# A change to a kernel

A Trainium2 kernel in raw Bass. Each change is traced through the code before it is run; then its result is given, and at the end why.

## The inputs

From the reference program:

~~~python
D_MODEL = 2048
BATCH = 1
SEQ = 256
DEPTH = 1
CHUNK = 64
N_MEM = 256
N_BRANCH = 3
D_CONV = D_MODEL // 2
CONV_WIDTH = 31
ATTN_HEAD_DIM = 64
D_ATTN = D_MODEL // 2
N_ATTN_HEADS = D_ATTN // ATTN_HEAD_DIM
LEFT_CHUNKS = 8
BAND = LEFT_CHUNKS + 1
MAX_REL = 256
N_MEM_HEADS = 4
D_MEM = D_MODEL // 2
MEM_HEAD_DIM = D_MEM // N_MEM_HEADS
D_FF = ((8 * D_MODEL // 3 + 255) // 256) * 256
FFN_CONV_WIDTH = 3
D_IN = 2 * D_CONV + 3 * D_ATTN + D_MEM + N_BRANCH * D_MODEL
SPLITS = (2 * D_CONV, 2 * D_CONV + 3 * D_ATTN, 2 * D_CONV + 3 * D_ATTN + D_MEM)
EPS = 1e-6
NEG_INF = -1e30
HEAD_DIM = 64
N_MIXERS = 4
HEADS_PER_MIXER = 8
GROUP_WIDTH = HEADS_PER_MIXER * HEAD_DIM
MIX_WIDTH = N_MIXERS * GROUP_WIDTH
N_HEADS_TOTAL = N_MIXERS * HEADS_PER_MIXER
SCALE = HEAD_DIM ** -0.5
REL_BUCKETS = 32
REL_MAX_DIST = 2048
DILATED_CONFIGS = ((128, 1), (512, 4), (2048, 16))
SWA_WINDOW = 128
SWA_KV_HEADS = 2
MOBA_BLOCK = 256
MOBA_TOPK = 3
NSA_KV_HEADS = 2
NSA_CMP_BLOCK = 32
def setup_inputs(seed=0):
    out = dict(first_inputs(seed))
    for name, value in second_inputs(seed + 1).items():
        if name != "x":
            out[name + "_2"] = value
    return out
def setup_inputs(seed=0):
    import zlib
    import numpy as np
    out = dict(_drawn_inputs(seed))
    spreads = {}
    factors = {'mem_norm_g': 7.987,
     'gate_b': 2.787,
     'conv_b': 2.804,
     'conv_ln_b': 5.496,
     'rel_bias': 4.691,
     'ffn_conv_b': 2.709,
     'norm1_g_2': 8.0,
     'norm2_g_2': 3.362,
     'nsa_pe_k_2': 8.0,
     'nsa_cmp_w1_k_2': 2.932,
     'nsa_cmp_w2_k_2': 2.779,
     'sinks_2': 64.0,
     'mix_norm_g_2': 8.0,
     'final_g_2': 7.968}
    for name, (base, spread) in spreads.items():
        noise = np.random.default_rng([zlib.crc32(name.encode()), seed]).standard_normal(out[name].shape)
        drawn = base * np.exp(spread * noise) if base else spread * noise
        out[name] = __import__('jax').numpy.asarray(drawn.astype(out[name].dtype))
    for name, factor in factors.items():
        out[name] = (out[name] * factor).astype(out[name].dtype)
    return out
~~~

## The kernel

This version passes the check below. Parts that the changes do not touch are left out, as marked.

~~~python
from contextlib import ExitStack, contextmanager
import numpy as np
import concourse.bass as bass
from concourse import mybir
F32 = mybir.dt.float32
F32R = mybir.dt.float32r
U32 = mybir.dt.uint32
ALU = mybir.AluOpType
ACT = mybir.ActivationFunctionType
AX = mybir.AxisListType
P = 128
S = 256
D = 2048
DC = D // P
# ... lines 15 to 21 left out
NE = 16
EPS = 1e-6
# ... lines 24 to 201 left out
NORMS = [("mem", 16), ("x", 16), ("lnmean", 8), ("lnvar", 8), ("ffn", 16), ("final", 16),
         ("norm1", 16), ("mixb", 4), ("mixd", 4), ("mixa", 4), ("mixc", 4), ("norm2", 16), ("final2", 16)]
NORM_AT = {n: k for k, (n, _) in enumerate(NORMS)}
FAST = ["ffn", "norm1", "norm2"]
PRE_AT, _at = {}, 0
for _name, _n in NORMS:
    PRE_AT[_name] = _at
    _at += 0 if _name in ["mem", "lnmean", "final"] + FAST else _n
RUN = ["mem", "x", "ffn", "final", "norm2", "final2"]
GROUPS = {n: 3 if n in RUN else 0 if n in ("lnmean", "norm1") else k // 4 for n, k in NORMS}
SQ_AT, _at = {}, 0
for _name, _ in NORMS:
    SQ_AT[_name] = _at
    _at += GROUPS[_name]
ROOTS = ["mem", "x", "lnvar", "ffn", "norm1", "final", "mixb", "mixd", "mixa", "mixc", "norm2", "final2"]
ROOT_AT = {n: k for k, n in enumerate(ROOTS)}
SPLITS = [("mem", 16), ("x", 16), ("oa", 8), ("om", 8), ("cv", 8), ("merged", 16), ("ffn", 16),
          ("norm1", 16), ("mixb", 4), ("mixd", 4), ("mixa", 4), ("mixc", 4), ("norm2", 16)]
SPLIT_AT, _at = {}, 0
for _name, _n in SPLITS:
    SPLIT_AT[_name] = (_at, _n)
    _at += _n
def split_end(name):
# ... lines 225 to 231 stand in the diff
          cmpmask_d, tab_d, sinks_d, rbias_d, router_d, gd_d, w2_d, pe_d, grp_d, tri_d, out, fbias_d):
    with ExitStack() as ctx:
        def sb(name, shape, dt=F32):
            return ctx.enter_context(nc.sbuf_tensor(name, shape, dt))
# ... lines 236 to 252 left out
        ones = sb("ones", [P, P])
        ident = sb("ident", [P, P])
        small = sb("small", [P, 912])
        rstd = sb("rstd", [P, S])
# ... lines 257 to 266 left out
        psS = psY[:, 0:2, :]
        psP = psY[:, 2, :]
        psO = psY[:, 3, :]
        psN = psO[:, 0:S]
        psF = psY[:, 2, 0:S]
        psM = psO[:, S:2 * S]
# ... lines 273 to 275 left out
        L = {n: sem(f"loaded_{n}") for n in
             ("par", "par_mem", "mem0", "mem1", "mem2", "mem3", "x", "x_again", "ident", "tables", "sinks", "cmp", "gd", "router", "crow")}
        names = ["ones_set", "squares_ready", "sums_part", "variance_ready", "std_ready", "normed_ready",
                 "act_hi_ready", "act_lo_ready", "scores_ready", "max_ready", "exp_ready", "recip_ready",
                 "probs_ready", "probs_transposed", "probs_copied", "pv_ready", "head_out", "centered",
                 "conv_in", "conv_done", "dve_step", "merged_ready", "taps_done",
# ... lines 282 to 288 stand in the diff
                 "gate_lower", "gate_whole", "up_lower", "scattered", "scatter_added", "output_stored", "final_ready", "masks_set", "c_act",
                 "mean_sums", "lanes_added", "ffn_lower", "ffn_y", "gates_half", "lower_copied", "lower_pairs", "gated_product", "gate_done", "glu_done", "wo_added", "pool_step", "last_squares", "gain_squares", "gain_lanes",
                 "gain_last_squares", "gain_sums", "rstd_ready", "normed_pairs", "tail_chunk",
                 "carried", "pre_ready", "rstd_columns", "rstd_columns_copied", "conv_lane", "centred_lane", "first_hi", "first_lo"]
        W = {n: sem(n) for n in names}
# ... lines 294 to 302 left out
        def chunks(a, n):
            return pool[:, a:a + n, :]
        def flat(a, n):
            return pool[:, a:a + n, :].rearrange("p c s -> p (c s)")
        X, MEMX, KM, VM = 0, 16, 32, 40
        QM, Q, CV = 48, 56, 64
        K, V = 16, 24
        SQ = 64
# ... lines 311 to 313 left out
        B0, B1, B2 = 0, 16, 32
        H = 32
        ADA, CROW = (0, 8, 62), 52
        US, YS, HF = 20, 25, 48
# ... lines 318 to 334 stand in the diff
        def one(name, src, c):
            return cv[:, c, :] if name in ("cv", "lnvar") else pool[:, src + c, :]
        us = flat(US, 5)[:, 0:4 * (S + 2)].rearrange("p (c s) -> p c s", c=4)
        _cols = [0]
# ... lines 339 to 350 left out
        aff = col(2 * NE)
        w8, m8, g8 = col(8), col(16), col(16)
        score, emask, picked = col(2 * NE), col(2 * NE), col(2 * NE)
        pair, gi2, one_hot, gid, best = col(8), col(2), col(8), col(4), col(4)
        cw, cw_big, cw_sum, in_group, rank8, rank, key = col(8), col(8), col(2), col(8), col(8), col(2), col(6)
        cs = col(12)
        rcol = col(2)
# ... lines 358 to 363 left out
        def _(sp):
# ... lines 365 to 393 left out
            for g in range(4):
                sp.dma_start(chunks(MEMX + 4 * g, 4), mem_d[:, 4 * g:4 * g + 4, :]).then_inc(L[f"mem{g}"], 16)
# ... lines 396 to 437 left out
            sp.wait_ge(W["group_ids"], 1)
# ... lines 439 to 463 left out
            for p in range(8):
                sp.wait_ge(W["final_ready"], p + 1)
                sp.dma_start(out[:, 2 * p:2 * p + 2, :], chunks(PRE + 2 * p, 2)).then_inc(W["output_stored"], 16)
            sp.wait_ge(W["output_stored"], 128)
        @block.scalar
        def _(act):
            def split(t):
# ... lines 471 to 474 left out
                nc.scalar.activation(w_hi[:, t.k % SPL, :], raw[:, t.k % RAW, :], ACT.Copy).then_inc(hi_done, 1)
# ... lines 476 to 517 left out
            def square(name, g, src, sq=SQ):
                at = SQ_AT[name] + g
                wait(act, W["sums_part"], at - 1)
                nc.scalar.activation(chunks(sq + 4 * (at % 2), 4), (cv[:, 4 * g:4 * g + 4, :] if name == "lnvar" else chunks(src + 4 * g, 4)),
                                     ACT.Square).then_inc(W["squares_ready"], 1)
            def group_squares(name, g, src, sq):
                if g == 0:
                    wait(act, W["sums_part"], SQ_AT[name])
                if g == 2:
                    act.wait_ge(W["lanes_added"], 3 * RUN.index(name) + 1)
                nc.scalar.activation(chunks(sq + 4 * (g % 2), 4), chunks(src + 4 * g, 4), ACT.Square)\
                    .then_inc(W["squares_ready"], 1)
            def last_square(name, c, src, sq):
                if c == 0:
                    act.wait_ge(W["lanes_added"], 3 * RUN.index(name) + 2)
                nc.scalar.activation(pool[:, sq + 4 + c, :], pool[:, src + 12 + c, :], ACT.Square)\
                    .then_inc(W["last_squares"], 1)
            def gain_square(g, c):
                if c == 0 and g > 1:
                    act.wait_ge(W["gain_lanes"], g - 1)
                ins = nc.scalar.activation(pool[:, GAIN_SQ + 4 * (g % 2) + c, :], pool[:, H + 4 * g + c, :], ACT.Square,
                                           scale=pc("final_norm_g", 4 * g + c))
                if g == 3:
                    ins.then_inc(W["gain_last_squares"], 1)
# ... lines 542 to 551 stand in the diff
                    nc.scalar.activation(a_hi[:, c:c + 2, :], chunks(src + c, 2), ACT.Copy).then_inc(W["act_hi_ready"], 2)
            def hi_shifted(name, src, bias, part=range(DC)):
                for c in part:
                    pair_waits(name, c)
                    nc.scalar.activation(a_hi[:, c, :], pool[:, src + c, :], ACT.Identity, bias=bias[:, c:c + 1])\
                        .then_inc(W["act_hi_ready"], 1)
            def std(name):
                act.wait_ge(W["variance_ready"], NORM_AT[name] + 1)
                nc.scalar.activation(var[:, :], var[:, :], ACT.Sqrt).then_inc(W["std_ready"], 1)
            def hi(name, src, dst, bias=None, pre=None, part=None):
                for c in range(SPLIT_AT[name][1]) if part is None else part:
                    if pre:
                        act.wait_ge(W["normed_ready"], PRE_AT[pre] + c + 1)
                    nc.scalar.activation(a_hi[:, dst + c, :], one(name, src, c), ACT.Identity,
                                         bias=zero if bias is None else bias[:, c:c + 1])\
                        .then_inc(W["act_hi_ready"], 1)
            def attend(units, at, scratch, ticks=None):
                n = len(units)
                for u in range(n + 3) if ticks is None else ticks:
# ... lines 571 to 579 left out
                    if u < n:
                        unit, slot = units[u], (at + u) % 2
                        act.wait_ge(W["max_ready"], at + u + 1)
                        for qt in range(2):
# ... lines 584 to 589 left out
                            if unit["kind"] == "sink":
                                h = unit["head"]
                                last = nc.scalar.activation(esink[:, j:j + 1], nmx[:, j:j + 1], ACT.Exp,
                                                            bias=sinks[:, h:h + 1])
# ... lines 594 to 613 left out
            act.dma_start(ident[:, :], ident_d).then_inc(L["ident"], 16)
            split(Tile(2))
            for k in range(HC):
# ... lines 617 to 620 left out
                if k == 1:
                    act.dma_start(chunks(X, DC), x_d).then_inc(L["x"], 16)
# ... lines 623 to 654 left out
            for n in range(2 * HC):
# ... lines 656 to 660 left out
                nc.scalar.activation(pool[:, GLU + n % 4, :], lower_sums(t), ACT.Copy).then_inc(W["lower_copied"], 1)
# ... lines 662 to 666 left out
            def gate_sigmoid(n):
                t = Tile(BASE["gates"] + n)
                act.wait_ge(emptied["D"], t.emptied("D"))
                nc.scalar.activation(pool[:, gate_slot(n), :], pool[:, gate_slot(n), :], ACT.Sigmoid,
                                     bias=pc("gate_b", n)).then_inc(W["gate_done"], 1)
            act.wait_ge(W["conv_in"], 2 + HC)
            for n in range(3 * DC):
# ... lines 674 to 680 left out
                nc.scalar.activation(pool[:, gate_slot(n), :], lower_sums(t), ACT.Copy).then_inc(W["lower_copied"], 1)
# ... lines 682 to 705 left out
            for k in range(HC):
                lower_pair("ym", k)
                if k == 1:
                    std("lnvar")
                    for c in range(HC):
                        act.wait_ge(W["normed_ready"], PRE_AT["lnvar"] + c + 1)
                        nc.scalar.activation(cv[:, c, :], cv[:, c, :], ACT.Silu,
                                             bias=pc("ln_b", c)).then_inc(W["cv_silu"], 1)
# ... lines 714 to 728 left out
            for k in range(DC):
# ... lines 730 to 735 left out
                nc.scalar.activation(pool[:, PRE + k, :], pool[:, H + k, :], ACT.Identity, bias=zero,
                                     scale=pc("ffn_norm_g", k)).then_inc(W["pre_ready"], 1)
# ... lines 738 to 740 left out
            def up_lower(t, k, g, half):
                act.wait_ge(W["pairs_read"], 4 * g + (2 * half + k // 2 + 1))
                act.wait_ge(used, (t + k).count())
                nc.scalar.activation(us[:, k, 2:2 + S], psT[:, (t + k).k % 2, S:2 * S], ACT.Copy).then_inc(W["ffn_lower"], 1)
            def up_last_tap(t, k, g, half):
                f = 8 * g + (4 * half + k)
                act.wait_ge(emptied["D"], (t + k).emptied("D"))
                nc.scalar.activation(pool[:, YS + k, :], us[:, k, 2:2 + S], ACT.Identity, scale=pc("fconv_w", 2 * 88 + f),
                                     bias=pc("fconv_b", f)).then_inc(W["ffn_y"], 1)
# ... lines 750 to 752 left out
            def hidden_hi(t, g):
                act.wait_ge(W["pairs_read"], 4 * g + 6)
                act.wait_ge(used, t.count())
                nc.scalar.activation(h_hi[:, :, :], chunks(HF, 4), ACT.Copy).then_inc(W["hidden_hi"], 1)
            def ffn_groups():
# ... lines 758 to 793 left out
                nc.scalar.activation(h_hi[:, 3, :], pool[:, HF + 3, :], ACT.Copy).then_inc(W["hidden_hi"], 1)
# ... lines 795 to 818 left out
            act.wait_ge(W["variance_ready"], NORM_AT["norm1"] + 1)
            nc.scalar.activation(pool[:, VAR2, :], pool[:, VAR2, :], ACT.Sqrt, bias=zero, scale=1.0 / D)\
                .then_inc(W["std_ready"], 1)
# ... lines 822 to 830 left out
            nc.scalar.activation(hflat[:, 0:384], flat(GDRAW, 2)[:, 0:384], ACT.Copy).then_inc(W["gd_hi"], 1)
            def mix_squares(m):
                name = "mix" + m
                act.wait_ge(W["sums_part"], SQ_AT[name])
# ... lines 835 to 837 left out
            def mix_hi(m):
# ... lines 839 to 841 left out
                for c in range(4):
                    act.wait_ge(W["normed_ready"], PRE_AT[name] + c + 1)
                    dst = h_hi[:, c, :] if m == "b" else a_hi[:, 4 * "dac".index(m) + c, :]
                    nc.scalar.activation(dst, pool[:, q + c, :], ACT.Copy).then_inc(W["act_hi_ready"], 1)
            def cmp_hi(r):
# ... lines 847 to 849 left out
                nc.scalar.activation(hflat[:, 512:992], flat(KP, 2)[:, 0:480], ACT.Copy).then_inc(W["cmp_hi"], 1)
            for n, (kind, dest, x) in enumerate(SECOND):
# ... lines 852 to 867 left out
                if n == 8:
                    act.wait_ge(W["gd_sums"], 1)
                    nc.scalar.activation(pool[0:24, GSIG, :], psO[0:24, 0:S], ACT.Sigmoid).then_inc(W["gd_sigmoid"], 1)
# ... lines 871 to 878 left out
                elif kind == "rows":
                    act.wait_ge(used, t.count())
                    sums = psT[:, SLOT2[n], 0:S]
                    if dest - K2 in SECOND_KEYS:
                        nc.scalar.activation(pool[:, dest, :], sums, ACT.Identity, bias=zero, scale=upper_half)
                        nc.scalar.activation(pool[:, SECOND_KEYS[dest - K2], :], sums, ACT.Identity, bias=zero,
                                             scale=lower_half).then_inc(emptied["A"], 1)
                    else:
                        nc.scalar.activation(pool[:, dest, :], sums, ACT.Copy, scale=x).then_inc(emptied["A"], 1)
# ... lines 888 to 893 left out
            for g in range(4):
                if g < 3:
                    act.wait_ge(emptied["D"], OWN[:BASE["moe"] - 3 + g].count("D"))
                    group_squares("norm2", g, H, SQ)
                for c in range(4 * g, 4 * g + 4):
                    if g == 3:
                        if c < 15:
                            act.wait_ge(W["tail_chunk"], 3 + c - 11)
                        else:
                            act.wait_ge(emptied["D"], OWN[:BASE["moe"]].count("D"))
# ... lines 904 to 913 stand in the diff
            def token_copies(part):
                for n in part:
                    act.wait_ge(W["tokens_turned"], n + 1)
                    nc.scalar.activation(flat(XT + 8 * (n % 2) + 2 * (n // 2), 2),
                                         psT[:, n % 4 // 2, 512 * (n % 2):512 * (n % 2) + 512], ACT.Copy)\
# ... lines 919 to 925 stand in the diff
            token_copies(range(2, 4))
            hi_shifted("norm2", PRE2, mod[:, 48:64], range(12, DC))
            token_copies(range(4, 6))
            t = Tile(BASE["moe"])
            wait(act, used, (t + -SPL).count())
            for p in range(4):
# ... lines 932 to 935 left out
                nc.scalar.activation(w_hi[:, t.k % SPL, 512 * p:512 * p + 512], raw[:, t.k % RAW, 512 * p:512 * p + 512],
                                     ACT.Copy).then_inc(W["expert_hi"] if p < 3 else hi_done, 1)
# ... lines 938 to 941 left out
            pairs = psS.rearrange("p a b -> p (a b)")
            nc.scalar.activation(pt_r[:, :, :].rearrange("p c s -> p (c s)"), pairs[:, 0:3 * S], ACT.Copy)
            nc.scalar.activation(cs, pairs[:, 3 * S:3 * S + 12], ACT.Copy).then_inc(W["perms_copied"], 1)
# ... lines 945 to 980 left out
            def window_hi(s, part):
                n = P if s < 3 else HT
                for b in part:
                    act.wait_ge(W["gathered"], 4 * GATHERED_AS[s] - 3 + b)
                    src = psY[:, b, :] if s == 3 else psT[:, 0, 512 * (b % 2):512 * (b % 2) + 512]
                    nc.scalar.activation(xw_hi[:, 4 * b:4 * b + 4, 0:n],
                                         src.rearrange("p (c t) -> p c t", c=4)[:, :, 0:n],
                                         ACT.Copy).then_inc(W["window_hi"], 1)
            def group_sums(e, n):
                act.wait_ge(used, down_at(e) + n + 1)
                nc.scalar.activation(flat(YS2 + 2 * n, 2), psY[:, n, :], ACT.Copy).then_inc(W["group_out"], 1)
# ... lines 992 to 1041 left out
            def final_gain(c):
                nc.scalar.activation(pool[:, PRE + c, :], pool[:, H + c, :], ACT.Identity, bias=zero,
                                     scale=pc("final2_g", c)).then_inc(W["pre_ready"], 1)
# ... lines 1045 to 1068 left out
        def _(pe):
            def idle_products(n, into=None):
                for _ in range(n):
                    nc.tensor.matmul(psS[:, 1, 0:P] if into is None else into, ones[:, :], ones[:, :],
                                     start=True, stop=True)
# ... lines 1074 to 1209 left out
            def norm_part(name, g, sq=SQ, into=psN):
# ... lines 1211 to 1215 left out
                last.then_inc(W["sums_part"], 1)
            def run_lane(name, lane, into=psN, start=True):
                wait(pe, W["variance_ready"], NORM_AT[name])
                pe.wait_ge(W["lanes_added"], 3 * RUN.index(name) + 3)
                nc.tensor.matmul(into, ones[:, :], pool[:, lane, :], start=start, stop=False)
            def run_last(name, c, sq, into=psN):
                pe.wait_ge(W["last_squares"], 4 * RUN.index(name) + c + 1)
                last = nc.tensor.matmul(into, ones[:, :], pool[:, sq + 4 + c, :], start=False,
                                        stop=c == 3 and name not in ("final", "final2"))
                if c == 3 and name != "final2":
                    last.then_inc(W["sums_part"], 3)
# ... lines 1227 to 1230 left out
            def norm(name, sq=SQ, into=psN):
                wait(pe, W["variance_ready"], NORM_AT[name])
# ... lines 1233 to 1310 left out
            for k in range(4, HC):
                feature_major(Tile(BASE["km"] + k))
                if k == 6:
                    pe.wait_ge(L["ident"], 16)
                    pe.wait_ge(W["rstd_ready"], 1)
# ... lines 1316 to 1330 left out
            pe.wait_ge(W["variance_ready"], 2)
# ... lines 1332 to 1355 left out
            nc.tensor.matmul(psN, ones[:, :], var[:, :], start=True, stop=True).then_inc(W["mean_sums"], 1)
            for k in range(4, HC):
                half_width(Tile(BASE["ya"] + k), 0)
            for k in range(HC):
                half_width(Tile(BASE["ym"] + k), 8, None if k else "om")
                if k == 1:
                    pe.wait_ge(W["variance_ready"], NORM_AT["lnvar"])
                    pe.wait_ge(W["centred_lane"], 1)
                    nc.tensor.matmul(psN, ones[:, :], pool[:, SQLN, :], start=True, stop=True).then_inc(W["sums_part"], 2)
# ... lines 1365 to 1379 left out
            def ffn_groups():
# ... lines 1381 to 1428 left out
                wait(pe, W["variance_ready"], NORM_AT["final"])
                for c in range(4):
                    if c == 3:
                        pe.wait_ge(W["lanes_added"], 3 * RUN.index("final") + 3)
# ... lines 1433 to 1449 left out
            def narrow_turned(n, src):
                for tt in range(2):
                    last = nc.tensor.transpose(psO[:, S + tt * n:S + tt * n + n], pool[0:n, src, tt * P:tt * P + P],
                                               ident[0:n, 0:n])
                return last
# ... lines 1455 to 1527 left out
            def second_ticks(n, half):
                for m in "bdac":
                    if n == MIX_STEP[m] + 1 and half == 0:
                        pe.wait_ge(W["variance_ready"], NORM_AT["mix" + m] + 1)
# ... lines 1532 to 1535 left out
            def mix_sums(m):
# ... lines 1537 to 1539 left out
                pe.wait_ge(W["variance_ready"], NORM_AT[name])
                pe.wait_ge(W["squares_ready"], SQ_AT[name] + 1)
                for c in range(4):
                    last = nc.tensor.matmul(psM, ones[:, :], pool[:, SQM + c, :], start=c == 0, stop=c == 3)
                last.then_inc(W["sums_part"], 1)
            for n in range(len(SECOND)):
# ... lines 1546 to 1553 left out
                if n == 7:
                    pe.wait_ge(W["gd_lo"], 1)
                    pe.wait_ge(W["variance_ready"], NORM_AT["norm1"] + 1)
                    narrow(24).then_inc(W["gd_sums"], 1)
                if n == 9:
                    pe.wait_ge(W["gd_sigmoid"], 1)
                    narrow_turned(24, GSIG).then_inc(W["gd_turned"], 1)
# ... lines 1561 to 1565 left out
            def logits(part):
                for c in part:
                    if c < 12:
                        pe.wait_ge(emptied["D"], OWN[:BASE["moe"] - 3 + c // 4].count("D"))
                    elif c < 15:
# ... lines 1571 to 1601 stand in the diff
                tt = n % 2
                for c in range(4):
                    dst = psT[:, n % 4 // 2, 512 * (n % 2) + P * c:512 * (n % 2) + P * c + P]
                    ch = 4 * (n // 2) + c
                    chunk_split("norm2", ch)
# ... lines 1607 to 1612 stand in the diff
                pe.wait_ge(W["one_hot"], 1)
                pe.wait_ge(L["router"], 32)
                tri = flat(TRI, 1)[:, P:2 * P]
                nc.tensor.matmul(psP[:, 0:4], ones[:, :], one_hot[:, 0:4], start=True, stop=False)
                nc.tensor.matmul(psP[:, 0:4], ones[:, :], one_hot[:, 4:8], start=False, stop=True)
                nc.tensor.matmul(psP[:, 4:8], tri, one_hot[:, 0:4], start=True, stop=True)
                nc.tensor.matmul(psP[:, 8:12], ones[:, :], one_hot[:, 0:4], start=True, stop=False)
# ... lines 1620 to 1628 stand in the diff
                for s in range(3):
                    for tt in range(2):
                        nc.tensor.transpose(pairs[:, s * S + tt * P:s * S + tt * P + P],
                                            pool[:, PERM + s, tt * P:tt * P + P], ident[:, :])
# ... lines 1633 to 1719 left out
            def window_down(e, n):
# ... lines 1721 to 1728 left out
                for c in range(4):
# ... lines 1730 to 1732 left out
                    first, end = opens(e) and c == 0, closes(e) and c == 3
# ... lines 1734 to 1840 left out
            wait(pe, W["variance_ready"], NORM_AT["final2"])
            pe.wait_ge(W["lanes_added"], 3 * RUN.index("final2") + 2)
# ... lines 1843 to 1845 left out
            pe.wait_ge(W["lanes_added"], 3 * RUN.index("final2") + 3)
            for c in range(2):
                last = nc.tensor.matmul(psF, ones[:, :], pool[:, HF + c, :], start=False, stop=c == 1)
            last.then_inc(W["sums_part"], 3)
        @block.vector
        def _(dve):
            step = Tally(W["dve_step"])
            def link(ins):
                dve.wait_ge(step.sem, step.add(ins))
# ... lines 1855 to 1868 left out
            def root(name, width, src=psN):
                m = NORM_AT[name]
                dve.wait_ge(W["sums_part"], SQ_AT[name] + GROUPS[name])
                nc.vector.tensor_scalar(var[:, :], src, 1.0 / width, EPS, ALU.mult, ALU.add)\
                    .then_inc(W["variance_ready"], 1)
                dve.wait_ge(W["std_ready"], m + (1 if m < NORM_AT["lnmean"] else 0))
                nc.vector.reciprocal(rstd[:, :], var[:, :]).then_inc(W["rstd_ready"], 1)
                dve.wait_ge(W["rstd_ready"], ROOT_AT[name] + 1)
            def root_both():
                dve.wait_ge(W["gain_sums"], 1)
                nc.vector.tensor_scalar(var[:, :], psN, 1.0 / D, EPS, ALU.mult, ALU.add)\
                    .then_inc(W["variance_ready"], 1)
                dve.wait_ge(W["variance_ready"], NORM_AT["final"] + 1)
                nc.vector.scalar_tensor_tensor(pool[:, VAR2, :], var[:, :], EPS * D, psM, ALU.mult, ALU.add)\
                    .then_inc(W["variance_ready"], 1)
                dve.wait_ge(W["std_ready"], NORM_AT["final"])
                nc.vector.reciprocal(pool[:, RSTD2, :], pool[:, VAR2, :]).then_inc(W["rstd_ready"], 1)
                dve.wait_ge(W["rstd_ready"], ROOT_AT["norm1"] + 1)
            def by_pairs(name, src, rows, bias=None):
                def scaled(p):
                    pair = chunks(src + 2 * p, 2)
                    nc.vector.tensor_tensor(pair, pair, rows.unsqueeze(1).to_broadcast([P, 2, S]), ALU.mult)\
                        .then_inc(W["normed_pairs"], 1)
# ... lines 1892 to 1902 left out
            def normed(name, src, dst, gain, part=None):
                for c in range(dict(NORMS)[name]) if part is None else part:
                    nc.vector.scalar_tensor_tensor(one(name, dst, c), one(name, src, c), gain[:, c:c + 1],
                                                   rstd[:, :], ALU.mult, ALU.mult).then_inc(W["normed_ready"], 1)
# ... lines 1907 to 1977 left out
            nc.vector.memset(ones[:, :], 1.0).then_inc(W["ones_set"], 1)
# ... lines 1979 to 2000 left out
                    nc.vector.tensor_copy(pool[:, KM + k, :], psT[:, t.k % 2, 0:S]).then_inc(emptied["D"], 1)
# ... lines 2002 to 2019 left out
            for k in range(HC):
# ... lines 2021 to 2026 left out
                if k == 7:
                    dve.wait_ge(W["rstd_columns"], 1)
                    nc.vector.tensor_copy(rcol, psP[:, 0:2]).then_inc(W["rstd_columns_copied"], 1)
# ... lines 2030 to 2042 left out
                nc.vector.scalar_tensor_tensor(dst, src, scale, dst, ALU.mult, ALU.add).then_inc(emptied["D"], 1)
# ... lines 2044 to 2074 left out
                nc.vector.tensor_tensor(glu, psT[:, t.k % 2, 0:S], glu, ALU.add).then_inc(emptied["D"], 1)
# ... lines 2076 to 2106 left out
                    nc.vector.tensor_tensor(gate, psT[:, t.k % 2, 0:S], gate, ALU.add).then_inc(emptied["D"], 1)
# ... lines 2108 to 2118 left out
                    nc.vector.tensor_tensor(whole, halves[:, :, 0, :], whole, ALU.add).then_inc(emptied["D"], 1)
# ... lines 2120 to 2131 left out
            nc.vector.tensor_scalar(rstd[:, :], psN, 1.0 / HALF, None, ALU.mult).then_inc(W["variance_ready"], 1)
            dve.wait_ge(W["variance_ready"], NORM_AT["lnmean"] + 1)
# ... lines 2134 to 2157 left out
                    nc.vector.tensor_tensor(h, psT[:, t.k % 2, 0:S], h, ALU.add).then_inc(emptied["D"], 1)
# ... lines 2159 to 2161 left out
            dve.wait_ge(W["pre_ready"], 16)
# ... lines 2163 to 2183 left out
                nc.vector.tensor_tensor(u, psT[:, (t + k).k % 2, 0:S], u, ALU.add).then_inc(emptied["D"], 1)
# ... lines 2185 to 2198 left out
                nc.vector.tensor_tensor(a, psT[:, (t + k).k % 2, :], a, ALU.add).then_inc(emptied["D"], 1)
# ... lines 2200 to 2323 left out
                nc.vector.tensor_copy(c_x, psT[0:2 * NCMP, SLOT2[n], 0:P]).then_inc(emptied["D"], 1)
# ... lines 2325 to 2332 left out
            def gelu_copied(r):
                dve.wait_ge(W["cmp_gelu_turned"], r + 1)
                nc.vector.tensor_copy(c_gt, psP[:, P:P + 2 * NCMP]).then_inc(W["cmp_gelu_copied"], 1)
            def cmp_ready(r):
# ... lines 2337 to 2341 left out
                else:
                    ins = nc.vector.tensor_copy(values_c[0:NCMP, :], psP[0:NCMP, 0:P])
# ... lines 2344 to 2347 left out
            def mix_variance(m):
                name = "mix" + m
                dve.wait_ge(W["sums_part"], SQ_AT[name] + 1)
                nc.vector.tensor_scalar(var[:, :], psM, 2.0 / HALF, EPS, ALU.mult, ALU.add)\
                    .then_inc(W["variance_ready"], 1)
            def mix_normed(m):
                name, q = "mix" + m, Q2 + MIX_Q[m]
                dve.wait_ge(W["std_ready"], NORM_AT[name])
                nc.vector.reciprocal(rstd[:, :], var[:, :]).then_inc(W["rstd_ready"], 1)
                dve.wait_ge(W["rstd_ready"], ROOT_AT[name] + 1)
                normed(name, q, q, pc("mix2_g", MIX_Q[m], 4))
            def mix_lo(m):
                name, q = "mix" + m, Q2 + MIX_Q[m]
                for c in range(4):
                    dve.wait_ge(W["act_hi_ready"], SPLIT_AT[name][0] + c + 1)
                    hi_c, lo_c = (h_hi[:, c, :], h_lo[:, c, :]) if m == "b" else \
                        (a_hi[:, 4 * "dac".index(m) + c, :], a_lo[:, 4 * "dac".index(m) + c, :])
                    nc.vector.tensor_tensor(lo_c, pool[:, q + c, :], hi_c.bitcast(F32), ALU.subtract)\
                        .then_inc(W["act_lo_ready"], 1)
            def router_parts():
                dve.wait_ge(L["router"], 32)
# ... lines 2369 to 2377 stand in the diff
                for m in "bdac":
                    if n == MIX_STEP[m] + 1:
                        mix_variance(m)
                if t.k + AHEAD < BASE["moe"]:
# ... lines 2382 to 2388 left out
                if n == 11:
                    dve.wait_ge(W["std_ready"], NORM_AT["norm1"])
                    nc.vector.reciprocal(rstd[:, :], var[:, :]).then_inc(W["rstd_ready"], 1)
                    dve.wait_ge(W["rstd_ready"], ROOT_AT["final"] + 1)
                if 18 <= n < 34:
                    c = n - 18
                    nc.vector.scalar_tensor_tensor(pool[:, H + c, :], pool[:, H + c, :], pc("final_norm_g", c), rstd[:, :],
                                                   ALU.mult, ALU.mult).then_inc(W["carried"], 1)
                if kind == "out":
                    dve.wait_ge(used, t.count())
                    dve.wait_ge(W["carried"], 16)
                    for c in range(4 * x, 4 * x + 4):
                        h = pool[:, H + c, :]
# ... lines 2402 to 2428 left out
                elif n == 9:
                    dve.wait_ge(W["gd_turned"], 1)
                    nc.vector.tensor_copy(gd, psO[:, S:S + 48]).then_inc(W["gd_ready"], 1)
                    dve.wait_ge(L["sinks"], 16 * SMALL_LOADS)
# ... lines 2433 to 2447 stand in the diff
                pair = chunks(PRE2 + 2 * p, 2)
                nc.vector.tensor_tensor(pair, pair, rows.unsqueeze(1).to_broadcast([P, 2, S]), ALU.mult)\
                    .then_inc(W["normed_pairs"], 1)
            def pair_lo(p):
                act_lo("norm2", PRE2, 0, bias=mod[:, 48:64], part=range(2 * p, 2 * p + 2))
            pair_scaled(0)
# ... lines 2454 to 2467 stand in the diff
                return x.unsqueeze(2).to_broadcast([P, 2, n])
            def per_row(x, n):
                return x.unsqueeze(1).to_broadcast([P, 2, n])
            def first_tile():
# ... lines 2472 to 2488 left out
            link(nc.vector.tensor_tensor(by_tile(score), by_tile(aff), per_row(rb, NE), ALU.add))
# ... lines 2490 to 2495 left out
            link(nc.vector.tensor_tensor(by_tile(pair), sums[:, :, 0, :], sums[:, :, 1, :], ALU.max))
            link(nc.vector.tensor_tensor(by_tile(g8)[:, :, 0:4], by_tile(g8)[:, :, 0:4], by_tile(pair), ALU.max))
            ranked(by_tile(g8))
            link(nc.vector.tensor_copy(gi2, idx[:, :, 0]))
            nc.vector.tensor_tensor(by_tile(one_hot), per_row(iota[:, 0:4], 4), per_tile(gi2, 4), ALU.is_equal)\
                .then_inc(W["one_hot"], 1)
            link(nc.vector.tensor_tensor(by_tile(emask), per_row(grp, NE), per_tile(gi2, NE), ALU.is_equal))
            link(nc.vector.tensor_tensor(score, score, emask, ALU.mult))
            pair_lo(2)
            dve.wait_ge(W["group_counts"], 1)
            link(nc.vector.scalar_tensor_tensor(w8[:, 0:4], psP[:, 0:4], 4.0, iota[:, 0:4], ALU.mult, ALU.subtract))
            link(nc.vector.max(m8[:, 0:8], w8))
# ... lines 2508 to 2515 stand in the diff
                                         gi2.unsqueeze(1).to_broadcast([P, 4, 2]), ALU.is_equal))
            nc.vector.reduce_sum(rank, by_tile(rank8), AX.X)
            link(nc.vector.tensor_scalar(emask, emask, -NEG, NEG, ALU.mult, ALU.add))
            nc.vector.scalar_tensor_tensor(key.rearrange("p (s t) -> p s t", t=2), rank.unsqueeze(1).to_broadcast([P, 3, 2]),
# ... lines 2520 to 2527 left out
            link(nc.vector.tensor_tensor(picked, picked, aff, ALU.mult))
            link(nc.vector.reduce_sum(by_tile(cw), picked.rearrange("p (t g e) -> p t e g", t=2, e=4), AX.X))
            link(nc.vector.reduce_sum(cw_sum, by_tile(cw), AX.X))
            link(nc.vector.reciprocal(cw_sum, cw_sum))
# ... lines 2532 to 2534 left out
            for s in range(3):
                for tt in range(2):
                    slots = pool[:, PERM + s, tt * P:tt * P + P]
                    numbers = flat(TRI, 1)[:, 0:P]
                    if s == 2:
                        slots = slots.rearrange("p (h t) -> p h t", h=2)
                        numbers = flat(TRI, 1)[:, 0:HT].unsqueeze(1).to_broadcast([P, 2, HT])
# ... lines 2542 to 2694 left out
            for p in range(8):
                dve.wait_ge(W["pre_ready"], 32 + 2 * p + 2)
# ... lines 2697 to 2700 left out
        def _(pl):
            def attend(units, at, scratch):
                for u, unit in enumerate(units):
                    pl.wait_ge(W["recip_ready"], at + u + 1)
# ... lines 2705 to 2711 left out
            def link(ins):
                pl.wait_ge(step.sem, step.add(ins))
            def lane_group(g, sq, lane, sem):
                b = sq + 4 * (g % 2)
                if g == 2 and LANES[sem] == "final2":
                    nc.gpsimd.tensor_tensor(chunks(b, 2), chunks(b, 2), chunks(b + 2, 2), ALU.add).then_inc(W[sem], 1)
# ... lines 2718 to 2723 left out
                pl.wait_ge(W[sem], (3 * RUN.index(LANES[sem]) if sem == "lanes_added" else 0) + g)
                nc.gpsimd.tensor_tensor(pool[:, lane, :], pool[:, lane, :], pool[:, b, :], ALU.add).then_inc(W[sem], 1)
            LANES = {}
            def lanes(name, sq, lane):
                LANES["lanes_added"] = name
                for g in range(3):
                    pl.wait_ge(W["squares_ready"], SQ_AT[name] + g + 1)
                    lane_group(g, sq, lane, "lanes_added")
            pl.dma_start(sinks, sinks_d.partition_broadcast(P)).then_inc(L["sinks"], 16)
            pl.dma_start(rb, rbias_d.partition_broadcast(P)).then_inc(L["sinks"], 16)
            pl.dma_start(grp, grp_d[:, 0:NE]).then_inc(L["sinks"], 16)
            pl.dma_start(iota, grp_d[:, NE:2 * NE]).then_inc(L["sinks"], 16)
            pl.dma_start(cm_add, cmpmask_d[:, 0:2 * NCMP]).then_inc(L["sinks"], 16)
            pl.dma_start(cm_mul, cmpmask_d[:, 2 * NCMP:4 * NCMP]).then_inc(L["sinks"], 16)
            lanes("mem", SQ, LANE)
            lanes("x", SQ, LANE)
            pl.wait_ge(W["act_lo_ready"], split_end("x"))
# ... lines 2741 to 2746 left out
            for c in range(1, HC):
                pl.wait_ge(W["conv_done"], c + 1)
                wait(pl, W["conv_lane"], c - 1)
# ... lines 2750 to 2752 left out
            for g in range(2):
                pl.wait_ge(W["squares_ready"], at + g + 1)
# ... lines 2755 to 2759 left out
            pl.wait_ge(W["merged_ready"], HC)
            pl.dma_start(chunks(H, DC), x_d).then_inc(L["x_again"], 16)
            pl.wait_ge(W["act_lo_ready"], split_end("merged"))
            pl.dma_start(flat(GDRAW, 2)[:, 0:384], gd_d).then_inc(L["gd"], 16)
            pl.dma_start(flat(CROW, 8), crow_d.partition_broadcast(P)).then_inc(L["crow"], 16)
            lanes("ffn", SQ, LANE)
            pl.wait_ge(W["ada_done"], 96)
            pl.dma_start(flat(Q2, 1)[0:32, 0:32], tab_d).then_inc(L["tables"], 16)
            pl.dma_start(flat(Q2 + 1, 2)[0:32, :], onehot_d).then_inc(L["tables"], 16)
            pl.dma_start(flat(Q2 + 3, 2)[0:32, :], maskrow_d).then_inc(L["tables"], 16)
            pl.wait_ge(W["hidden_lo"], G1)
            pl.dma_start(flat(28, 1)[:, 0:64], w2_d[0]).then_inc(L["cmp"], 16)
            pl.dma_start(flat(28, 1)[:, 64:P], w2_d[0]).then_inc(L["cmp"], 16)
            pl.dma_start(flat(28, 1)[:, P:P + 64], w2_d[1]).then_inc(L["cmp"], 16)
            for j in range(2):
                pl.dma_start(flat(29, 1)[64 * j:64 * j + 64, 0:64], pe_d).then_inc(L["cmp"], 16)
            LANES["lanes_added"] = "final"
            for g in range(3):
                pl.wait_ge(W["squares_ready"], SQ_AT["final"] + g + 1)
                lane_group(g, US, FINAL_LANE, "lanes_added")
                if g < 2:
                    pl.wait_ge(W["gain_squares"], g + 1)
                    lane_group(g, GAIN_SQ, GAIN_LANE, "gain_lanes")
            attend(SECOND_UNITS, 20, SC2)
            pl.wait_ge(W["head_out"], 52)
            pl.dma_start(flat(RRAW, 1)[:, 0:256], router_d).then_inc(L["router"], 16)
# ... lines 2786 to 2797 stand in the diff
          "tab", "sinks", "rbias", "router", "gd", "w2", "pe", "grp", "tri"]
def bucket(dist):
    dist = np.maximum(dist, 0)
    large = 16 + (np.log(np.maximum(dist, 1).astype(np.float32) / np.float32(16))
                  / np.float32(np.log(2048 / 16)) * np.float32(16)).astype(np.int32)
    return np.where(dist < 16, dist, np.minimum(large, 31))
def constants():
# ... lines 2805 to 2815 left out
    return dict(onehot=onehot, maskrow=maskrow, ident=np.eye(P, dtype=np.float32),
                cmpmask=cmpmask.astype(np.float32), grp=grp.astype(np.float32),
                tri=np.concatenate([np.tile(np.arange(1, P + 1), (P, 1)), np.triu(np.ones((P, P)), 1)], axis=1)
# ... lines 2819 to 2917 left out
~~~

## The check

Each version is built for the chip and then run in the instruction-level simulator with its race detector on. The run must end, and the outputs must be finite and agree with the reference within bounds. A version can fail by a data race, a semaphore race, a deadlock, NaN or inf, wrong values, a read of memory that it has not written, or a refusal by the build. The simulator fills memory that was never written with NaN and refuses most reads of bytes that still belong to an earlier tile. The race detector takes semaphore waits and drains, with what follows from them, as order. Queue order serves between TensorE's matmuls and transposes, except in the row-tile case below; on another engine it does not order a compute instruction's write after an earlier compute instruction's read, whatever the distance. It also counts as data races, when nothing orders them, two engines on one PSUM bank and 32-partition quadrant, reads included; two matmuls from different row tiles of one tiling mode into one bank and quadrant; and two Pool instructions in which different Q7 cores both read or both write the same 16 partitions, the cores being counted from each operand's start partition. A wait on an engine's compute instruction covers its earlier compute instructions. Most reads of SBUF or PSUM bytes last written under another tensor's name are refused, padding included.

## Change 1, to the kernel above

~~~diff
--- before.py
+++ after.py
@@ -225,7 +225,6 @@
     return sum(SPLIT_AT[name])
 ADA_FIRST = 6
 ADA_EACH = 9
-POOLED = 4
 def ada_place(k):
     return None if k % 4 == 3 else k - k // 4
 def build(nc, tiles, ada_tiles, x_d, mem_d, params_d, crow_d, rel_rev, onehot_d, maskrow_d, ident_d,
@@ -282,7 +281,7 @@
                  "silu_done", "pairs_read", "hidden_hi", "hidden_lo", "last_hidden_hi", "last_hidden_lo", "ada_done", "bias_rows", "bias_rows_copied",
                  "bias_rows_stored", "gd_hi", "gd_lo", "gd_sums", "gd_sigmoid", "gd_turned", "gd_ready", "cmp_in", "cmp_hi", "cmp_lo",
                  "cmp_gelu", "cmp_tanh", "cmp_gelu_turned", "cmp_gelu_copied", "cmp_out", "cmp_ready", "cv_silu", "router_ready",
-                 "router_sums", "logits_scaled", "router_sigmoid", "rstd_rows", "rstd_copied", "pairs_pooled", "one_hot", "group_counts", "group_ids", "ident_r_set",
+                 "router_sums", "logits_scaled", "router_sigmoid", "router_turned", "one_hot", "group_counts", "group_ids", "ident_r_set",
                  "tokens_turned", "tokens_copied", "perms_ready", "perms_turned", "perms_copied",
                  "expert_hi", "expert_lo", "gathered", "window_hi", "window_lo", "expert_silu", "expert_hidden",
                  "expert_turned", "expert_down", "group_out", "group_added", "rows_hi", "rows_lo",
@@ -318,17 +317,16 @@
         LANE, GAIN_SQ, FINAL_LANE, GAIN_LANE = 72, 62, 70, 71
         VAR2, RSTD2 = 16, 17
         PRE = 0
-        KP, SQM, GSIG = 30, 24, 62
+        KP, SQM, GSIG, RSIG = 30, 24, 62, 63
         GELU = 64
         SC1, SC2 = (0, 8, 12), (60, 28, 68)
         ROWS = 72
         ES, YS2, PERM, TRI = 52, 60, 68, 74
         XT = 0
-        GDRAW, RRAW, RDIAG, RSHIFT, PRE2 = 60, 60, 62, 63, 16
+        GDRAW, RRAW, RSHIFT, RSCALED, PRE2 = 60, 60, 62, 64, 16
         router_rows = flat(RRAW + 1, 1)
-        shift_part, shift_row = flat(RSHIFT, 1)[:, 0:NE], flat(RSHIFT, 1)[:, NE:2 * NE]
-        router_var = flat(RSHIFT, 1)[:, 2 * NE:2 * NE + 2]
-        psL, psC, psR = psM[:, 0:2 * NE], psS[:, 1, 0:2], psS[:, 0, 0:NE]
+        shift_part, shift_col = flat(RSCALED, 1)[:, 0:NE], flat(RSCALED + 1, 1)[0:NE, 0:1]
+        psL, psR = psP[0:NE, 0:S], psS[0:NE, 0, 0:1]
         slots = flat(CV, 11)[:, 0:(HC + 1) * (S + PAD)].rearrange("p (c s) -> p c s", c=HC + 1)
         hp = slots[:, 1:HC + 1, :]
         cv = slots[:, 0:HC, 0:S]
@@ -542,10 +540,7 @@
                 elif c == 3:
                     ins.then_inc(W["gain_squares"], 1)
             def pair_waits(name, c):
-                if name == "norm2" and c // 2 >= POOLED:
-                    act.wait_ge(W["pairs_pooled"], c // 2 - POOLED + 1)
-                else:
-                    act.wait_ge(W["normed_pairs"], 8 * FAST.index(name) + c // 2 + 1)
+                act.wait_ge(W["normed_pairs"], 8 * FAST.index(name) + c // 2 + 1)
             def hi_pairs(name, src):
                 for c in range(0, DC, 2):
                     pair_waits(name, c)
@@ -904,10 +899,7 @@
                         last_square("norm2", c - 12, H, SQ)
                     nc.scalar.activation(pool[:, PRE2 + c, :], pool[:, H + c, :], ACT.Identity, bias=zero,
                                          scale=scale2[:, c:c + 1]).then_inc(W["pre_ready"], 1)
-            act.wait_ge(W["variance_ready"], NORM_AT["norm2"] + 1)
-            nc.scalar.activation(rcol, router_var, ACT.Sqrt).then_inc(W["std_ready"], 1)
-            act.wait_ge(W["rstd_rows"], 1)
-            nc.scalar.activation(rstd[:, :], psP[:, 0:S], ACT.Copy).then_inc(W["rstd_copied"], 1)
+            std("norm2")
             act.wait_ge(used, BASE["moe"])
             nc.scalar.activation(warm_root, zero, ACT.Sigmoid)
             nc.scalar.activation(ident_r[:, :], ident[:, :], ACT.Copy).then_inc(W["ident_r_set"], 1)
@@ -919,7 +911,7 @@
                         .then_inc(W["tokens_copied"], 1)
             hi_shifted("norm2", PRE2, mod[:, 48:64], range(4))
             act.wait_ge(W["logits_scaled"], 1)
-            nc.scalar.activation(aff, aff, ACT.Sigmoid).then_inc(W["router_sigmoid"], 1)
+            nc.scalar.activation(pool[0:NE, RSIG, :], flat(RSCALED, 1)[0:NE, :], ACT.Sigmoid, bias=shift_col).then_inc(W["router_sigmoid"], 1)
             hi_shifted("norm2", PRE2, mod[:, 48:64], range(4, 8))
             token_copies(range(2))
             hi_shifted("norm2", PRE2, mod[:, 48:64], range(8, 12))
@@ -1571,31 +1563,18 @@
                         pe.wait_ge(W["tail_chunk"], 3 + c - 11)
                     else:
                         pe.wait_ge(emptied["D"], OWN[:BASE["moe"]].count("D"))
-                    for tt in range(2):
-                        last = nc.tensor.matmul(psL[:, NE * tt:NE * tt + NE], pool[:, H + c, tt * P:tt * P + P],
-                                                router_rows[:, NE * c:NE * c + NE], start=c == 0 and tt == 0, stop=c == DC - 1 and tt == 1)
-                return last
-            def column_sums(src, first, end):
-                for tt in range(2):
-                    last = nc.tensor.matmul(psC[:, tt:tt + 1], pool[:, src, tt * P:tt * P + P], ones[:, 0:1],
-                                            start=first and tt == 0, stop=end and tt == 1)
+                    last = nc.tensor.matmul(psL, router_rows[:, NE * c:NE * c + NE], pool[:, H + c, :],
+                                            start=c == 0, stop=c == DC - 1)
                 return last
             pe.wait_ge(W["router_ready"], 1)
-            pe.wait_ge(W["variance_ready"], NORM_AT["norm2"])
-            nc.tensor.matmul(psR, ones[:, :], shift_part, start=True, stop=True).then_inc(W["router_sums"], 1)
+            nc.tensor.matmul(psR, shift_part, ones[:, 0:1], start=True, stop=True).then_inc(W["router_sums"], 1)
             logits(range(2))
-            pe.wait_ge(W["lanes_added"], 3 * RUN.index("norm2") + 3)
-            column_sums(LANE, True, False)
+            run_lane("norm2", LANE)
             for c in range(4):
-                pe.wait_ge(W["last_squares"], 4 * RUN.index("norm2") + c + 1)
-                last = column_sums(SQ + 4 + c, False, c == 3)
+                run_last("norm2", c, SQ)
                 if c < 3:
                     logits([2 + c])
-            last.then_inc(W["sums_part"], 3)
-            logits(range(5, 8))
-            pe.wait_ge(W["rstd_ready"], ROOT_AT["norm2"] + 1)
-            nc.tensor.matmul(psP[:, 0:S], ones[:, :], flat(RDIAG, 1), start=True, stop=True).then_inc(W["rstd_rows"], 1)
-            logits(range(8, DC)).then_inc(W["router_sums"], 1)
+            logits(range(5, DC)).then_inc(W["router_sums"], 1)
             pe.wait_ge(W["ident_r_set"], 1)
             def turned_tokens(n):
                 wait(pe, W["tokens_copied"], n - 3)
@@ -1607,6 +1586,9 @@
                     nc.tensor.matmul(dst, a_hi[:, ch, tt * P:tt * P + P], ident_r[:, :], start=True, stop=False)
                     last = nc.tensor.matmul(dst, a_lo[:, ch, tt * P:tt * P + P], ident_r[:, :], start=False, stop=True)
                 last.then_inc(W["tokens_turned"], 1)
+            idle_products(3)
+            pe.wait_ge(W["router_sigmoid"], 1)
+            narrow_turned(NE, RSIG).then_inc(W["router_turned"], 1)
             for n in range(2):
                 turned_tokens(n)
             def group_counts():
@@ -1620,9 +1602,12 @@
                 nc.tensor.matmul(psP[:, 8:12], tri, one_hot[:, 4:8], start=False, stop=True)\
                     .then_inc(W["group_counts"], 1)
             group_counts()
-            for n in range(2, 8):
+            idle_products(8)
+            for n in range(2, 6):
                 turned_tokens(n)
-            idle_products(10)
+            idle_products(6)
+            for n in range(6, 8):
+                turned_tokens(n)
             def turned_perms():
                 pe.wait_ge(W["perms_ready"], 1)
                 pairs = psS.rearrange("p a b -> p (a b)")
@@ -2369,9 +2354,9 @@
                 raw_rows = flat(RRAW, 1).rearrange("p (c e) -> p c e", e=NE)
                 nc.vector.tensor_tensor(router_rows.rearrange("p (c e) -> p c e", e=NE), raw_rows,
                                         scale2[:, :].unsqueeze(2).to_broadcast([P, DC, NE]), ALU.mult)
-                link(nc.vector.tensor_tensor(flat(RDIAG, 1).rearrange("p (c e) -> p c e", e=NE), raw_rows,
+                link(nc.vector.tensor_tensor(flat(RSHIFT, 1).rearrange("p (c e) -> p c e", e=NE), raw_rows,
                                              mod[:, 48:64].unsqueeze(2).to_broadcast([P, DC, NE]), ALU.mult))
-                nc.vector.reduce_sum(shift_part, flat(RDIAG, 1).rearrange("p (c e) -> p e c", e=NE), AX.X)\
+                nc.vector.reduce_sum(shift_part, flat(RSHIFT, 1).rearrange("p (c e) -> p e c", e=NE), AX.X)\
                     .then_inc(W["router_ready"], 1)
             for n, (kind, what, x) in enumerate(SECOND):
                 t = Tile(BASE["two"] + n)
@@ -2433,15 +2418,8 @@
                     dve.wait_ge(W["gd_ready"], 1)
                 attend(SECOND_UNITS, 20, SC2, Q2, ticks_at(n, 1, N_UNITS + 4))
             dve.wait_ge(W["router_sums"], 1)
-            nc.vector.tensor_copy(shift_row, psR)
-            dve.wait_ge(W["sums_part"], SQ_AT["norm2"] + GROUPS["norm2"])
-            nc.vector.tensor_scalar(router_var, psC, 1.0 / D, EPS, ALU.mult, ALU.add).then_inc(W["variance_ready"], 1)
-            dve.wait_ge(W["std_ready"], NORM_AT["norm2"])
-            link(nc.vector.reciprocal(rcol, rcol))
-            nc.vector.tensor_tensor(flat(RDIAG, 1).rearrange("p (t n) -> p t n", t=2),
-                                    ident[:, :].unsqueeze(1).to_broadcast([P, 2, P]),
-                                    rcol.unsqueeze(2).to_broadcast([P, 2, P]), ALU.mult).then_inc(W["rstd_ready"], 1)
-            dve.wait_ge(W["rstd_copied"], 1)
+            nc.vector.tensor_copy(shift_col, psR)
+            root("norm2", D)
             dve.wait_ge(W["pre_ready"], 32)
             rows = rstd[:, :]
             def pair_scaled(p):
@@ -2454,14 +2432,12 @@
             pair_scaled(1)
             pair_lo(0)
             pair_scaled(2)
+            dve.wait_ge(W["router_sums"], 2)
+            nc.vector.tensor_tensor(flat(RSCALED, 1)[0:NE, :], psL, rstd[0:NE, :], ALU.mult).then_inc(W["logits_scaled"], 1)
             pair_lo(1)
-            dve.wait_ge(W["router_sums"], 2)
-            for tt in range(2):
-                ins = nc.vector.scalar_tensor_tensor(aff[:, NE * tt:NE * tt + NE], psL[:, NE * tt:NE * tt + NE],
-                                                     rcol[:, tt:tt + 1], shift_row, ALU.mult, ALU.add)
-            ins.then_inc(W["logits_scaled"], 1)
             pair_scaled(3)
-            dve.wait_ge(W["router_sigmoid"], 1)
+            dve.wait_ge(W["router_turned"], 1)
+            link(nc.vector.tensor_copy(aff, psO[:, S:S + 2 * NE]))
             def by_tile(x):
                 return x.rearrange("p (t n) -> p t n", t=2)
             def per_tile(x, n):
@@ -2508,8 +2484,11 @@
             nc.vector.max_index(idx_big[:, :], m8[:, 0:8], w8).then_inc(W["group_ids"], 1)
             dve.wait_ge(W["group_ids"], 1)
             link(nc.vector.tensor_copy(gid, idx_big[:, 0:4]))
+            pair_scaled(4)
             for p in range(3, 8):
                 pair_lo(p)
+                if p < 6:
+                    pair_scaled(p + 2)
             first_tile()
             nc.vector.tensor_tensor(rank8, psP[:, 4:12], one_hot, ALU.mult)
             link(nc.vector.tensor_tensor(in_group.rearrange("p (s t) -> p s t", t=2), gid.unsqueeze(2).to_broadcast([P, 4, 2]),
@@ -2786,12 +2765,6 @@
             pl.dma_start(flat(TRI, 1), tri_d).then_inc(L["router"], 16)
             pl.wait_ge(L["router"], 32)
             lanes("norm2", SQ, LANE)
-            pl.wait_ge(W["rstd_copied"], 1)
-            pl.wait_ge(W["pre_ready"], 32)
-            for p in range(POOLED, 8):
-                pair = chunks(PRE2 + 2 * p, 2)
-                nc.gpsimd.tensor_tensor(pair, pair, rstd[:, :].unsqueeze(1).to_broadcast([P, 2, S]), ALU.mult)\
-                    .then_inc(W["pairs_pooled"], 1)
             lanes("final2", HF, 56)
 SMALL_LOADS = 6
 INPUTS = ["tiles", "ada_tiles", "x", "mem", "params", "crow", "rel_rev", "onehot", "maskrow", "ident", "cmpmask",
~~~

### Trace

1. The diff, in order.
 - `POOLED` is removed.
 - Semaphores `rstd_rows`, `rstd_copied` and `pairs_pooled` are dropped; `router_turned` is added.
 - Addresses: `RSIG`=63, `RSHIFT`=62, `RSCALED`=64. `shift_part` becomes pool chunk 64, columns 0:16. `shift_col` becomes chunk 65, partitions 0:16, column 0. `psL` becomes `psP[0:16, 0:256]` (psY bank 2) and `psR` becomes `psS[0:16, 0, 0:1]` (bank 0).
 - Scalar: `pair_waits` uses `normed_pairs` only; `std("norm2")` replaces the column root; the sigmoid reads chunk 64 with bias `shift_col` and writes chunk 63.
 - Tensor: transposed logits, `run_lane`/`run_last`, idle products, and a `narrow_turned` of the sigmoid.
 - Vector: scratch at chunk 62, `root("norm2", D)`, the scaled logits, the copy into `aff`, and pairs 4 to 7 scaled on Vector.
 - Pool: the loop over pairs 4 to 7 is removed.

2. Shapes of the new logits. `matmul(psL, router_rows[:, 16c:16c+16], pool[:, H+c, :])` has a stationary operand [128,16], a moving operand [128,256] and an output [16,256]. That is 1 KiB of one bank, which is legal. The shift matmul has stationary `shift_part` [128,16] and moving `ones[:, 0:1]`, so its output is [16,1] and matches `psR`.

3. Do the open groups disturb each other? `psL` opens with `start` at c=0 in bank 2. `run_lane` opens `psN` in bank 3, and `psR` is in bank 0. The Trainium skill's PSUM page limits a starting matmul's clearing to its own 2 KiB bank and the quadrants it writes. Three banks therefore keep three groups apart.

4. Counts for the norm. `RUN.index("norm2")` is 4, so `run_lane` waits for `lanes_added` ≥ 15. `run_last` waits for `last_squares` ≥ 17, 18, 19 and 20. Since norm2 is not among `("final", "final2")`, c=3 closes the group and adds 3 to `sums_part`, matching `GROUPS["norm2"]` = 3. `NORM_AT["norm2"]` is 11. `run_lane` waits for `variance_ready` through the helper `wait`, and `root` then adds one for `std`. These counts agree.

5. Pairs. Vector now scales p=0, 1, 2, 3, then 4, then p+2 for p=3, 4, 5, which is 5, 6, 7. All eight are scaled in order. `pair_waits` with c=15 needs 8·2+7+1 = 24, the eighth norm2 increment. Pair 5 is scaled after `pair_lo(3)`, which needs only pair 3's high half.

6. Is there a cycle? The sigmoid waits for `logits_scaled`, given after `pair_lo(0)` and `pair_scaled(2)`. Scalar's earlier `range(4)` needs only pairs 0 and 1. Tensor waits for `router_sigmoid` and turns it, and Vector waits for `router_turned`. Scalar's `range(4, 8)` needs pair 3, scaled before that wait. No cycle shows in the printed lines.

7. The turned sigmoid. `narrow_turned(16, 63)` writes `psO[:, 256:272]` and `psO[:, 272:288]`, and Vector copies 32 columns into `aff`, tile by tile. Vector's read of `psN` in the same bank came earlier, in `root`, before `logits_scaled`. The chain `logits_scaled` → `router_sigmoid` → transpose orders the bank.

8. Who else owns chunks 64 and 65 while the shift lives there? The layout says `SQ = 64`. Scalar runs `group_squares("norm2", g, H, SQ)`, writing `chunks(sq + 4 * (g % 2), 4)`: g=0 writes chunks 64–67, g=1 writes 68–71, g=2 writes 64–67 again. Pool's `lanes("norm2", SQ, LANE)` reads and sums those chunks. In the old layout the shift sat in chunk 63, outside this range.

9. The first clash is `shift_part` at chunk 64, columns 0:16. Vector writes it in `router_parts`, ending in `router_ready`. Tensor reads it in `matmul(psR, shift_part, ones[:, 0:1], ...)`, issued after the whole `SECOND` loop and a wait for `router_ready` ≥ 1. Scalar's g=0 write waits only for `sums_part` ≥ `SQ_AT["norm2"]` and `emptied["D"]` at `OWN[:BASE["moe"] - 3]`. That count can be met while Tensor still has later output tiles to run before the shift matmul.

10. Does any wait put Scalar's write after Tensor's read? The g=0 write depends on the evacuation of an earlier output tile, whose matmuls precede the shift matmul. Tensor signals the read through `router_sums`, for which `group_squares` does not wait. In the other direction, Tensor waits only for `router_ready` just before the read, and Vector gives that. Neither order is enforced. Where `router_parts` is called is left out, but its position does not order the Tensor read against the Scalar write. On the likely schedule the squares have replaced the shift weights, so the values would be wrong as well.

11. The second clash is `shift_col`, chunk 65, column 0, partitions 0:16. Vector writes it by `tensor_copy(shift_col, psR)` after `router_sums` ≥ 1 and before `root`. Scalar's g=2 squares write chunk 65 after `lanes_added` ≥ 13 and an output-tile count. Pool works on chunks 64–67 for g=0 and g=2. None of them waits for the copy, and the copy waits for neither `lanes_added` nor `sums_part`. If the copy comes early, g=2 overwrites the sigmoid bias; if late, it may alter a square before Pool sums it.

12. The scaled logits at chunk 64 fare better. They are written after `root`, which needs `sums_part`, which follows `lanes_added` ≥ 15, so the squares there are finished. The fault lies with the two shift operands, which live before the norm ends.

13. Idle products write bank 1 with finite ones. The added ones come after the last logits and before `turned_perms` refills that bank. Vector's `psR` read is in bank 0, so these matmuls do not collide with it.

14. Weighing. Counts, banks and shapes hold. Moving the shift into the square buffers leaves a Scalar write against a Tensor read on chunk 64, and Scalar and Pool accesses against a Vector write on chunk 65, with no ordering wait. Wrong values would follow, but the race detector should report the unordered accesses first. A data race is the forecast.

Verdict before the run: it fails with a data race (chance of passing: 5 in 100).

### Result

The version failed with a data race.

~~~text
RaceCondition: Single-core race (core 0)
WRITE(pool) without proper synchronization with prior op READ(pool) which is Pool instruction #215, but this WRITE is only synchronized with Pool instructions through #211.
Prior Instruction I-22942 :  PL TensorTensor wait:S[pool_step]>=28 out=[dt.float32@pool_set+18432:[[19200, 128], [1, 256]]] in=[dt.float32@pool_set+16384:[[19200, 128], [1, 256]], dt.float32@pool_set+16640:[[19200, 128], [1, 256]]] op=AluOpType.add  update:S[lanes_added]++1
Current Instruction I-21706 : DVE TensorReduce wait:S[dve_step]>=551 out=[dt.float32@pool_set+16384:[[19200, 128], [1, 16]]] in=[dt.float32@pool_set+15872:[[19200, 128], [1, 16], [16, 16]]] op=AluOpType.add axis=AxisListType.X  update:S[router_ready]++1
~~~

## Trying a fix

Step 8 found the shared buffer. The current Vector `TensorReduce` writes `shift_part` at 16384 = 64·256; Pool #215, norm2's g=0 lane sum, reads 16384 and 16640 into `LANE` (18432), and Vector covers Pool only through #211. Chunk 65's `shift_col`, step 11, must move too.

~~~diff
--- before.py
+++ after.py
@@ -326,5 +326,5 @@
         GDRAW, RRAW, RSHIFT, RSCALED, PRE2 = 60, 60, 62, 64, 16
         router_rows = flat(RRAW + 1, 1)
-        shift_part, shift_col = flat(RSCALED, 1)[:, 0:NE], flat(RSCALED + 1, 1)[0:NE, 0:1]
+        shift_part, shift_col = flat(RSIG, 1)[:, 0:NE], flat(RSHIFT, 1)[0:NE, 0:1]
         psL, psR = psP[0:NE, 0:S], psS[0:NE, 0, 0:1]
         slots = flat(CV, 11)[:, 0:(HC + 1) * (S + PAD)].rearrange("p (c s) -> p c s", c=HC + 1)
~~~

Both shift operands leave chunks 64 to 71. Chunk 63 held the shift before the change; the sigmoid overwrites it only after `router_sums` and `logits_scaled`. Chunk 62 is dead after the reduction, which `router_ready` and `router_sums` order before the copy. Bias and sigmoid output stay in different chunks. The scaled logits on chunk 64 follow `sums_part`. The remaining risk is a second fault in left-out uses of banks or chunks, which seems small. Chance of passing: 87 in 100.

The patched version passed the check.

The pass confirms that moving both operands out of the square buffers is enough for the check; `shift_col`'s half was not run alone, and the patched version was not run on a chip. The patch cures the fault by separating addresses, with no added wait and no part of the change given up. "norm2's g=0 lane sum" is likely rather than shown, since it rests partly on left-out lines of `lane_group`.

## Why change 1 failed

The rule, from the message, is that a write needs a wait covering an earlier read of the same bytes by another engine. Vector's printed wait in `router_parts` is `dve.wait_ge(L["router"], 32)`. Pool passes the same count and then starts its lanes, so nothing printed tells Vector that a lane add has ended. Before the change `shift_part` stood in chunk 63, apart from the squares, and needed no such wait.

A chip would be exposed too: the Trainium skill's architecture overview calls unsynced concurrent access to the same memory a real hazard. A reduction landing between Scalar's square and Pool's read would corrupt the norm sum (not run).

The trace in hindsight. Steps 8 and 9 decided it: `shift_part` in chunk 64, where norm2's squares live, with no order. The trace paired Tensor's read with Scalar's write; it did not name the reported pair, Vector's reduction against Pool's lane read.

Step 10's "the squares have replaced the shift weights" was a guess. If the lane add is norm2's, as is likely, the group-0 squares were read before the reduction wrote, so they did not replace it; group 2 is not shown.

Step 11's `shift_col` clash was not reported by the run. The patched version removes it by using chunk 62, and its pass also settles, for the check, the doubts on banks, waits and pair order.

To carry over. When a change moves scratch to another slot of a shared pool, list every engine's reads and writes of that slot over the scratch's lifetime, and require that the scratch's first write is ordered after the earlier accesses of those bytes, and that the next owner's first write is ordered after the scratch's last read. A wait that already follows from others is enough.
